# A change to a kernel

A Trainium2 kernel in Tile for eight cores. Each change is traced through the code before it is run; then its result is given, and at the end why.

## The inputs

From the reference program:

~~~python
D_MODEL = 2048
BATCH = 1
SEQ = 512
DEPTH = 1
W_CONV = D_MODEL // 2
CONV_GROUPS = 8
W_MLSTM = D_MODEL - W_CONV
N_HEADS_M = 4
HEAD_DIM_M = W_MLSTM // N_HEADS_M
CONV_WIDTH = 3
CHUNK = 64
D_FF = 5632
LN_EPS = 1e-5
HEAD_NORM_EPS = 1e-6
N_IN = 3 * W_CONV + 4 * W_MLSTM + 2 * N_HEADS_M
kernel_name = "hybrid_shortconv_mlstm_convffn_deepnorm"
_drawn_inputs = setup_float32
def setup_float32(seed: int = 0) -> dict:
    key = jax.random.key(0)
    ks = jax.random.split(key, 16)
    beta = (8 * DEPTH) ** -0.25
    nrm = jax.random.normal
    x = nrm(ks[0], (BATCH, SEQ, D_MODEL), jnp.float32)
    col_scale = jnp.ones((N_IN,), jnp.float32)
    col_scale = col_scale.at[2 * W_CONV:3 * W_CONV].set(beta)
    col_scale = col_scale.at[3 * W_CONV + 2 * W_MLSTM:3 * W_CONV + 3 * W_MLSTM].set(beta)
    w_in = nrm(ks[1], (DEPTH, D_MODEL, N_IN), jnp.float32) * (D_MODEL ** -0.5) * col_scale
    b_i = 0.1 * nrm(ks[2], (DEPTH, N_HEADS_M), jnp.float32)
    b_f = jnp.linspace(3.0, 6.0, N_HEADS_M, dtype=jnp.float32) + 0.1 * nrm(ks[3], (DEPTH, N_HEADS_M), jnp.float32)
    b_gates = jnp.concatenate([b_i, b_f], axis=-1)
    w_sc_conv = nrm(ks[4], (DEPTH, CONV_WIDTH, W_CONV), jnp.float32) * (CONV_WIDTH ** -0.5)
    mh_gain = 1.0 + 0.02 * nrm(ks[5], (DEPTH, W_MLSTM), jnp.float32)
    w_out = nrm(ks[6], (DEPTH, D_MODEL, D_MODEL), jnp.float32) * (D_MODEL ** -0.5) * beta
    ln1_g = 1.0 + 0.02 * nrm(ks[7], (DEPTH, D_MODEL), jnp.float32)
    ln1_b = 0.02 * nrm(ks[8], (DEPTH, D_MODEL), jnp.float32)
    w_up = nrm(ks[9], (DEPTH, D_MODEL, 2 * D_FF), jnp.float32) * (D_MODEL ** -0.5)
    w_ffn_conv = nrm(ks[10], (DEPTH, CONV_WIDTH, 2 * D_FF), jnp.float32) * (CONV_WIDTH ** -0.5)
    b_ffn_conv = 0.02 * nrm(ks[11], (DEPTH, 2 * D_FF), jnp.float32)
    w_down = nrm(ks[12], (DEPTH, D_FF, D_MODEL), jnp.float32) * (D_FF ** -0.5) * beta
    ln2_g = 1.0 + 0.02 * nrm(ks[13], (DEPTH, D_MODEL), jnp.float32)
    ln2_b = 0.02 * nrm(ks[14], (DEPTH, D_MODEL), jnp.float32)
    return {"x": x, "w_in": w_in, "b_gates": b_gates, "w_sc_conv": w_sc_conv,
            "mh_gain": mh_gain, "w_out": w_out, "ln1_g": ln1_g, "ln1_b": ln1_b,
            "w_up": w_up, "w_ffn_conv": w_ffn_conv, "b_ffn_conv": b_ffn_conv,
            "w_down": w_down, "ln2_g": ln2_g, "ln2_b": ln2_b}
def setup_float32(seed=0):
    import zlib
    import numpy as np
    out = dict(_drawn_inputs(seed))
    spreads = {}
    factors = {'mh_gain': 21.367,
     'ln1_g': 2.709,
     'ln1_b': 2.721,
     'b_ffn_conv': 6.774,
     'ln2_g': 7.7,
     'ln2_b': 7.74}
    for name, (base, spread) in spreads.items():
        noise = np.random.default_rng([zlib.crc32(name.encode()), seed]).standard_normal(out[name].shape)
        drawn = base * np.exp(spread * noise) if base else spread * noise
        out[name] = __import__('jax').numpy.asarray(drawn.astype(out[name].dtype))
    for name, factor in factors.items():
        out[name] = (out[name] * factor).astype(out[name].dtype)
    return out
def setup_inputs():
    return {k: jnp.asarray(v).astype(jnp.bfloat16) for k, v in setup_float32(0).items()}
~~~

## The kernel

This version passes the check below.

~~~python
from concourse import bass, mybir
from concourse.libnrt import (
    PhysicalAddress,
    TRN2_NUM_CORES_PER_NODE,
    get_dma_mask_from_physical,
    logical_to_physical_core_id,
)
S = 512
D = 2048
FF = 5632
ALPHA = 2.0 ** 0.25
LN_EPS = 1e-5
HN_EPS = 1e-6
GROUPS = [list(range(8))]
NODE = TRN2_NUM_CORES_PER_NODE
def input_shard_spec():
    c = ("core_a", "core_b", "hbm")
    return {
        "w_out": (None, None, c),
        "w_down": (None, None, c),
        "w_sc_conv": (None, None, c),
        "mh_gain": (None, c),
        "ln2_g": (None, c),
        "ln2_b": (None, c),
    }
def _partners(node_id_4):
    phys = [logical_to_physical_core_id(lg, node_id_4, trn_type="TRN2") for lg in range(NODE)]
    out = {}
    for lg, p in enumerate(phys):
        q = phys[lg ^ 1]
        out[p] = (q, get_dma_mask_from_physical(p, q))
    return out
def kernel(tc, ins, outs):
    nc = tc.nc
    bf = mybir.dt.bfloat16
    f32 = mybir.dt.float32
    A = mybir.ActivationFunctionType
    M = mybir.AluOpType
    E = mybir.EngineType
    ds = bass.ds
    pid = nc.partition_id()
    x, w_in, w_up, w_dn, w_out = ins["x"], ins["w_in"], ins["w_up"], ins["w_down"], ins["w_out"]
    same = _partners(0) == _partners(1)
    ctxs = []
    def enter(c):
        v = c.__enter__()
        ctxs.append(c)
        return v
    P = enter(tc.sbuf_pool(name="per", bufs=1))
    PS = enter(tc.psum_pool(name="ps", bufs=6))
    PT = enter(tc.psum_pool(name="pt", bufs=2))
    def mm_tile():
        return PS.tile([128, 512], f32, name="mm", tag="mm")
    CA = 256
    wua = P.tile([128, 2, 8, 2, CA], bf, name="wua")
    wub = P.tile([128, 2, 8, 2, 704 - CA], bf, name="wub")
    wuh = P.tile([128, 2, 8, 2, 64], bf, name="wuh")
    zg = [P.tile([128, 8, S], bf, name=f"zg{j}") for j in range(2)]
    prm = P.tile([128, 128], bf, name="prm")
    pf = P.tile([128, 80], f32, name="pf")
    gb = P.tile([128, 16, 2], bf, name="gb")
    own = P.tile([128, 2, 2], f32, name="own")
    idb = P.tile([128, 128], bf, name="idb")
    idf = P.tile([128, 128], f32, name="idf")
    onesf = P.tile([128, 128], f32, name="onesf")
    triu = P.tile([128, 128], f32, name="triu")
    mhalf = P.tile([128, 4], f32, name="mhalf")
    l2g = P.tile([128, 256], bf, name="l2g")
    l2b = P.tile([128, 256], bf, name="l2b")
    zb = P.tile([128, 2, S], bf, name="zb")
    x1a = P.tile([128, 2, S], bf, name="x1a")
    rbc = P.tile([128, S], f32, name="rbc")
    nbc = P.tile([128, S], f32, name="nbc")
    GB = P.tile([128, 11, 2], f32, name="GB")
    stg = P.tile([128, 8, 8], f32, name="stg")
    junk = P.tile([1, 4], f32, name="junk")
    early_cm = tc.sbuf_pool(name="early", bufs=1)
    EP = early_cm.__enter__()
    w1_cm = tc.sbuf_pool(name="wk1", bufs=2)
    W = w1_cm.__enter__()
    xT = EP.tile([128, 16, S], bf, name="xT")
    wo = EP.tile([128, 16, 256], bf, name="wo")
    ycv = EP.tile([128, 8, S], bf, name="ycv")
    yml = EP.tile([128, 8, S], bf, name="yml")
    mqk = EP.tile([128, 2, S], bf, name="mqk")
    pqk = EP.tile([128, 2, S], bf, name="pqk")
    vall = EP.tile([128, 2, 4, 128], bf, name="vall")
    onesb = EP.tile([128, 1], bf, name="onesb")
    win = EP.tile([128, 16, 7, 128], bf, name="win")
    wg = EP.tile([128, 16, 8], bf, name="wg")
    warm = EP.tile([128, S], bf, name="warm")
    head = pid // 2
    enter(tc.manual_schedule())
    nc.vector.memset(warm[:], 0.0)
    wir = w_in[0, :, 0:7168].rearrange("(k p) (j c) -> p k j c", p=128, j=7)
    def load_win(k0, kn, j):
        nc.sync.dma_start(out=win[:, k0:k0 + kn, j, :], in_=wir[:, k0:k0 + kn, j, ds(pid * 128, 128)])
    nc.gpsimd.memset(prm[:], 0.0)
    for c in range(4):
        for k in range(4 * c, 4 * c + 4):
            e = nc.sync if k % 4 == 1 else nc.scalar
            e.dma_start_transpose(out=xT[:, k, :], in_=x[0, :, k * 128:(k + 1) * 128])
        for j in (3, 4, 5):
            load_win(4 * c, 4, j)
        if c == 0:
            nc.sync.dma_start(out=wg[:], in_=w_in[0, :, 7168:7176].rearrange("(k p) c -> p k c", p=128))
    nc.vector.memset(onesf[:], 1.0)
    nc.vector.memset(mhalf[:], -0.5)
    nc.vector.memset(onesb[:], 1.0)
    nc.vector.memset(junk[:], 0.0)
    nc.scalar.activation(junk[:, 0:1], junk[:, 0:1], A.Softplus)
    q = nc.gpsimd
    nc.gpsimd.affine_select(out=idf[:], in_=onesf[:], pattern=[[1, 128]], compare_op=M.is_equal,
                            fill=0.0, base=0, channel_multiplier=-1)
    nc.gpsimd.affine_select(out=triu[:], in_=onesf[:], pattern=[[1, 128]], compare_op=M.is_ge,
                            fill=0.0, base=0, channel_multiplier=-1)
    bgt = P.tile([128, 8], bf, name="bgt")
    bg = P.tile([128, 2], f32, name="bg")
    q.dma_start(out=bgt[:], in_=ins["b_gates"][0:1, :].broadcast_to([128, 8]))
    wfc, bfc = ins["w_ffn_conv"], ins["b_ffn_conv"]
    q.dma_start(out=prm[44:47, :], in_=ins["w_sc_conv"][0])
    q.dma_start(out=prm[47:48, :], in_=ins["mh_gain"][0:1, :])
    q.dma_start(out=prm[48:64, :], in_=ins["ln1_g"][0].rearrange("(j c) -> j c", c=128))
    q.dma_start(out=prm[64:80, :], in_=ins["ln1_b"][0].rearrange("(j c) -> j c", c=128))
    for h, base in ((0, 0), (1, FF)):
        for t in range(3):
            q.dma_start(out=prm[h * 15 + t * 5:h * 15 + t * 5 + 5, :],
                        in_=wfc[0, t, ds(pid * 704 + base, 640)].rearrange("(j c) -> j c", c=128))
        q.dma_start(out=prm[30:33, h * 64:h * 64 + 64], in_=wfc[0, :, ds(pid * 704 + base + 640, 64)])
        q.dma_start(out=prm[33 + 5 * h:38 + 5 * h, :],
                    in_=bfc[0, ds(pid * 704 + base, 640)].rearrange("(j c) -> j c", c=128))
        q.dma_start(out=prm[43:44, h * 64:h * 64 + 64], in_=bfc[0:1, ds(pid * 704 + base + 640, 64)])
    q.dma_start(out=l2g[:], in_=ins["ln2_g"][0:1, :].broadcast_to([128, 256]))
    q.dma_start(out=l2b[:], in_=ins["ln2_b"][0:1, :].broadcast_to([128, 256]))
    nc.vector.tensor_copy(idb[:], idf[:])
    wt = PS.tile([128, S], f32, name="mm", tag="mm")
    for _ in range(6):
        nc.tensor.matmul(wt[:], lhsT=warm[:, 0:128], rhs=warm[:], start=True, stop=True)
    for j in (1, 2, 0, 6):
        for c in range(2):
            load_win(8 * c, 8, j)
    wor = w_out[0].rearrange("(k p) c -> p k c", p=128)
    for k in range(0, 16, 4):
        nc.sync.dma_start(out=wo[:, k:k + 4, :], in_=wor[:, k:k + 4, :])
    wur = w_up[0].rearrange("(r j p) f -> p j r f", j=2, p=128)
    def load_up(t, c0, cn, j, st_):
        for r in range(0, 8, st_):
            for h, base in ((0, 0), (1, FF)):
                nc.sync.dma_start(out=t[:, j, r:r + st_, h, :],
                                  in_=wur[:, j, r:r + st_, ds(pid * 704 + base + c0, cn)])
    load_up(wua, 0, CA, 0, 2)
    load_up(wua, 0, CA, 1, 2)
    load_up(wub, CA, 704 - CA, 0, 1)
    cc_cm = tc.collective(replica_groups=GROUPS,
                          shared_outs=[ycv[:], yml[:], zg[0][:], zg[1][:], pqk[:], vall[:], stg[:]], sems=7)
    qp, kp, vp = mm_tile(), mm_tile(), mm_tile()
    gp = PT.tile([128, 4, 8], f32, name="tp", tag="tp")
    nc.tensor.matmul(gp[:].rearrange("p b c -> p (b c)"), lhsT=warm[:, 0:128], rhs=warm[:, 0:32], start=True, stop=False)
    for k in range(16):
        for t, j in ((qp, 3), (kp, 4), (vp, 5)):
            nc.tensor.matmul(t[:], lhsT=win[:, k, j, :], rhs=xT[:, k, :], start=(k == 0), stop=(k == 15))
        for b in range(4):
            nc.tensor.matmul(gp[:, b, :], lhsT=xT[:, k, b * 128:(b + 1) * 128], rhs=wg[:, k, :],
                             start=False, stop=(k == 15 and b == 3))
    vT = W.tile([128, S], bf, name="vT", bufs=1)
    gs = W.tile([128, 4, 8], f32, name="gs", bufs=1)
    nc.scalar.mul(mqk[:, 0, :], qp[:], 1.0 / 16.0)
    nc.vector.tensor_copy(vT[:], vp[:])
    nc.vector.tensor_copy(bg[:, 0:1], bgt[:, ds(head, 1)])
    nc.vector.tensor_scalar(bg[:, 1:2], bgt[:, ds(head + 4, 1)], -1.0, None, op0=M.mult)
    nc.vector.tensor_copy(gs[:], gp[:])
    nc.scalar.copy(mqk[:, 1, :], kp[:])
    def proj(j, mids={}):
        t = mm_tile()
        for k in range(16):
            if k in mids:
                mids[k]()
            nc.tensor.matmul(t[:], lhsT=win[:, k, j, :], rhs=xT[:, k, :], start=(k == 0), stop=(k == 15))
        return t
    xdone = W.tile([128, 16], bf, name="xdone", bufs=1)
    nc.gpsimd.tensor_copy(xdone[:], xT[:, :, 0])
    cc = cc_cm.__enter__()
    sems = cc.sems
    npeer = bin(_partners(0)[0][1]).count("1")
    def pair_send(dst_ap, src_ap, sem):
        for arm in tc.SwitchCoreId([E.Pool], n=NODE if same else 4 * NODE):
            dst, mask = _partners(arm.node_id_4 & 1)[arm.pa.phys]
            pa = PhysicalAddress.from_phys(dst)
            cc.remote_dma(dst_ap, src_ap, remote_sem=sem, pid=pa.pnc, routing_id=pa.rid, dma_engine_mask=mask)
        cc.wait_inc(sem, npeer, acquire=[dst_ap])
    pair_send(pqk[:], mqk[:], sems[0])
    sp_ = W.tile([128, 4], f32, name="sp_", bufs=1)
    pre = W.tile([128, 4], f32, name="pre", bufs=1)
    acol = W.tile([128, 4], f32, name="acol", bufs=1)
    nF = W.tile([128, 4], f32, name="nF", bufs=1)
    dga = W.tile([128, 4, 128], f32, name="dga", bufs=1)
    Mb = W.tile([128, S], f32, name="Mb", bufs=1)
    nc.scalar.activation(sp_[:], gs[:, :, ds(head + 4, 1)].rearrange("p b o -> p (b o)"), A.Softplus, scale=-1.0, bias=bg[:, 1:2])
    nc.scalar.activation(junk[:, 0:1], junk[:, 0:1], A.Exp)
    nc.vector.memset(pre[:, 0:1], 0.0)
    nc.vector.tensor_tensor_scan(pre[:, 1:4], sp_[:, 0:3], sp_[:, 0:3], 0.0, op0=M.add, op1=M.bypass)
    vtp = PT.tile([128, S], bf, name="tp", tag="tp")
    Fp = PT.tile([128, 4], f32, name="tp", tag="tp")
    def mid_v():
        for b in range(4):
            nc.tensor.transpose(vtp[:, b * 128:(b + 1) * 128], vT[:, b * 128:(b + 1) * 128], idb[:])
    def mid_F():
        nc.tensor.matmul(Fp[:], lhsT=triu[:], rhs=sp_[:], start=True, stop=False)
        nc.tensor.matmul(Fp[:], lhsT=onesf[:], rhs=pre[:], start=False, stop=True)
        nc.vector.scalar_tensor_tensor(acol[:], gs[:, :, ds(head, 1)].rearrange("p b o -> p (b o)"), bg[:, 0:1], Fp[:],
                                       op0=M.add, op1=M.add)
        for b in range(4):
            nc.vector.tensor_scalar(dga[:, b, :], idf[:], acol[:, b:b + 1], None, op0=M.mult)
        nc.vector.tensor_copy(nF[:], Fp[:])
        nc.vector.tensor_copy(vall[:, 0], vtp[:].rearrange("p (b e) -> p b e", b=4))
    abp = mm_tile()
    def mid_ab():
        for b in range(4):
            nc.tensor.matmul(abp[:, b * 128:(b + 1) * 128], lhsT=onesf[:], rhs=dga[:, b, :], start=True, stop=True)
        nc.vector.tensor_tensor_scan(Mb[:], abp[:], dga[:].rearrange("p b c -> p (b c)"), 0.0, op0=M.max, op1=M.bypass)
    ccp = proj(1, {4: mid_v, 6: mid_F, 13: mid_ab})
    pair_send(vall[:, 1], vall[:, 0], sems[6])
    cc_sb = W.tile([128, S], bf, name="ccsb", bufs=1)
    nc.scalar.copy(cc_sb[:], ccp[:])
    Dms = []
    for b in range(4):
        n = S - 128 * b
        Dm = W.tile([128, n], f32, name=f"Dm{b}", bufs=1)
        nc.scalar.activation(Dm[:, 0:n], Mb[:, b * 128:S], A.Exp, bias=acol[:, b:b + 1], scale=-1.0)
        nc.gpsimd.affine_select(out=Dm[:, 0:128], in_=Dm[:, 0:128], pattern=[[1, 128]], compare_op=M.is_ge,
                                fill=0.0, base=0, channel_multiplier=-1)
        Dms.append(Dm)
    mx = W.tile([128, 4, 128], f32, name="mx", tag="fa", bufs=3)
    emn = W.tile([128, 4], f32, name="emn", bufs=1)
    nc.gpsimd.tensor_tensor(mx[:], Mb[:].rearrange("p (b c) -> p b c", b=4), idf[:].unsqueeze(1).to_broadcast([128, 4, 128]), op=M.mult)
    ptp = PT.tile([128, 80], bf, name="tp", tag="tp")
    def mid_p():
        nc.tensor.transpose(ptp[:], prm[0:80, :], idb[0:80, 0:80])
        nc.scalar.copy(pf[:], ptp[:])
    chp = proj(2, {8: mid_p})
    nc.gpsimd.tensor_copy(gb[:].rearrange("p k two -> p two k"), pf[:, 48:80].rearrange("p (two k) -> p two k", two=2))
    nc.gpsimd.tensor_copy(own[:, 0, :], pf[:, ds(48 + 2 * pid, 2)])
    nc.gpsimd.tensor_copy(own[:, 1, :], pf[:, ds(64 + 2 * pid, 2)])
    ch = W.tile([128, S + 2], bf, name="ch", bufs=1)
    nc.gpsimd.memset(ch[:, 0:2], 0.0)
    sps = [mm_tile(), mm_tile(), mm_tile()]
    spo = [sps[0][:, 0:512], sps[1][:, 0:384], sps[2][:, 0:256], sps[2][:, 256:384]]
    for b in range(4):
        nc.tensor.matmul(spo[b], lhsT=mqk[:, 1, b * 128:(b + 1) * 128], rhs=mqk[:, 0, b * 128:S], start=True, stop=False)
        nc.tensor.matmul(spo[b], lhsT=pqk[:, 1, b * 128:(b + 1) * 128], rhs=pqk[:, 0, b * 128:S], start=False, stop=True)
    nc.vector.tensor_tensor(ch[:, 2:S + 2], chp[:], cc_sb[:], op=M.mult)
    t0 = W.tile([128, S], f32, name="t0", tag="fa", bufs=3)
    t1 = W.tile([128, S], f32, name="t1", tag="fa", bufs=3)
    nc.scalar.activation(t0[:], ch[:, 2:S + 2], A.Copy, scale=pf[:, 46:47])
    ST = []
    for b in range(4):
        n = S - 128 * b
        st = W.tile([128, n], bf, name=f"st{b}", bufs=1)
        nc.vector.tensor_tensor(st[:, 0:n], spo[b], Dms[b][:, 0:n], op=M.mult)
        ST.append(st)
    nc.vector.scalar_tensor_tensor(t1[:], ch[:, 1:S + 1], pf[:, 45:46], t0[:], op0=M.mult, op1=M.add)
    nc.vector.scalar_tensor_tensor(t0[:], ch[:, 0:S], pf[:, 44:45], t1[:], op0=M.mult, op1=M.add)
    xo = W.tile([128, 2, S], bf, name="xo", bufs=1)
    nc.gpsimd.tensor_copy(xo[:], xT[:, ds(pid * 2, 2), :])
    xg = W.tile([128, 2, S], f32, name="xg", bufs=1)
    for j in range(2):
        nc.gpsimd.tensor_scalar(xg[:, j, :], xo[:, j, :], own[:, 0, j:j + 1], ALPHA, op0=M.mult, op1=M.mult)
    mc = W.tile([128, 4], f32, name="mc", bufs=1)
    nc.vector.tensor_reduce(mc[:], mx[:], axis=mybir.AxisListType.X, op=M.add)
    nc.vector.tensor_tensor(mc[:], nF[:], mc[:], op=M.subtract)
    nc.scalar.activation(emn[:], mc[:], A.Exp)
    hg2 = W.tile([128, 1], f32, name="hg2", bufs=1)
    nc.vector.tensor_scalar(hg2[:], pf[:, 47:48], 0.5, None, op0=M.mult)
    hn = W.tile([128, 4, 128], bf, name="hn", bufs=1)
    dnp = PT.tile([128, 4], f32, name="tp", tag="tp")
    nps = [mm_tile(), mm_tile()]
    mv = W.tile([128, 4, 2], f32, name="mv", bufs=1)
    def mid_num():
        for b in range(4):
            npz = nps[b // 2][:, (b % 2) * 256:(b % 2) * 256 + 256]
            for s in range(b + 1):
                nc.tensor.matmul(npz.rearrange("p (h e) -> p h e", h=2), lhsT=ST[s][:, (b - s) * 128:(b - s + 1) * 128],
                                 rhs=vall[:, :, s, :], start=(s == 0), stop=(s == b))
            for s in range(b + 1):
                nc.tensor.matmul(dnp[:, b:b + 1], lhsT=ST[s][:, (b - s) * 128:(b - s + 1) * 128], rhs=onesb[:],
                                 start=(s == 0), stop=(s == b))
    cbp = proj(0, {6: mid_num})
    for b in range(4):
        bs = W.tile([128, 6], f32, name="bs")
        nc.vector.bn_stats(bs[:], nps[b // 2][:, (b % 2) * 256:(b % 2) * 256 + 256])
        nc.vector.bn_aggr(mv[:, b, :], bs[:])
    dn_ = W.tile([128, 4, 4], f32, name="dn", bufs=1)
    nc.vector.scalar_tensor_tensor(dn_[:, 1], dnp[:], -1.0, emn[:], op0=M.mult, op1=M.max)
    nc.vector.tensor_tensor(dn_[:, 0], dnp[:], dn_[:, 1], op=M.max)
    nc.vector.reciprocal(dn_[:, 1], dn_[:, 0])
    nc.vector.tensor_tensor(dn_[:, 2], mv[:, :, 1], dn_[:, 1], op=M.mult)
    nc.vector.tensor_tensor(dn_[:, 2], dn_[:, 2], dn_[:, 1], op=M.mult)
    nc.vector.tensor_scalar(dn_[:, 2], dn_[:, 2], HN_EPS, None, op0=M.add)
    nc.gpsimd.tensor_tensor(dn_[:, 3], dn_[:, 2], mhalf[:], op=M.pow)
    ymine = W.tile([128, S], bf, name="ymine", bufs=1)
    nc.vector.tensor_tensor(ymine[:], cbp[:], t0[:], op=M.mult)
    cc.remote_dma_broadcast_einops(ycv[:], ymine[:], remote_sem=sems[1], repeat="R p f -> S p R f")
    cc.wait_inc(sems[1], 16, acquire=[ycv[:]])
    nc.vector.tensor_tensor(dn_[:, 3], dn_[:, 3], dn_[:, 1], op=M.mult)
    for b in range(4):
        nc.vector.tensor_scalar(hn[:, b, :], nps[b // 2][:, (b % 2) * 256:(b % 2) * 256 + 128], mv[:, b, 0:1],
                                dn_[:, 3, b:b + 1], op0=M.subtract, op1=M.mult)
    htp = PT.tile([128, S], bf, name="tp", tag="tp")
    def mid_h():
        for b in range(4):
            nc.tensor.transpose(htp[:, b * 128:(b + 1) * 128], hn[:, b, :], idb[:])
    op_ = proj(6, {14: mid_h})
    th = W.tile([128, S], f32, name="th", tag="fa", bufs=3)
    nc.scalar.activation(th[:], op_[:], A.Tanh, scale=0.5)
    nc.scalar.activation(junk[:, 1:2], junk[:, 1:2], A.Silu)
    hgs = W.tile([128, S], f32, name="hgs", tag="fa", bufs=3)
    nc.vector.tensor_scalar(hgs[:], htp[:], hg2[:], None, op0=M.mult)
    ymm = W.tile([128, S], bf, name="ymm", bufs=1)
    nc.vector.scalar_tensor_tensor(ymm[:], th[:], 1.0, hgs[:], op0=M.add, op1=M.mult)
    cc.remote_dma_broadcast_einops(yml[:], ymm[:], remote_sem=sems[2], repeat="R p f -> S p R f")
    cc.wait_inc(sems[2], 16, acquire=[yml[:]])
    zp = [mm_tile(), mm_tile()]
    def zmm(j, half, src):
        for r in range(8):
            nc.tensor.matmul(zp[j][:], lhsT=wo[:, 8 * half + r, j * 128:(j + 1) * 128], rhs=src[:, r, :],
                             start=(half == 0 and r == 0), stop=(half == 1 and r == 7))
    def w_mm(out, i, j, r, rhs, start, stop):
        if i < 10:
            c = (i // 2) * 128
            w = wua[:, j, r, i % 2, c:c + 128] if c < CA else wub[:, j, r, i % 2, c - CA:c - CA + 128]
            nc.tensor.matmul(out, lhsT=w, rhs=rhs, start=start, stop=stop)
        else:
            nc.tensor.matmul(out, lhsT=wuh[:, j, r].rearrange("p h c -> p (h c)"), rhs=rhs, start=start, stop=stop)
    gbp = PS.tile([128, 11, 2], f32, name="mm", tag="mm")
    gbw = mm_tile()
    def gb_mm(i, js=(0, 1)):
        for j in js:
            for r in range(8):
                w_mm(gbp[:, i, :], i, j, r, gb[:, 2 * r + j, :], j == 0 and r == 0, j == 1 and r == 7)
    gb_mm(0)
    gb_mm(1)
    zmm(0, 0, ycv)
    zmm(1, 0, ycv)
    gb_mm(2)
    gb_mm(3)
    stp = PT.tile([128, 4, 2], f32, name="tp", tag="tp")
    zs = [W.tile([128, S], bf, name=f"zs{j}", bufs=1) for j in range(2)]
    sq = [W.tile([128, S], bf, name=f"sq{j}", bufs=1) for j in range(2)]
    for j in range(2):
        zmm(j, 1, yml)
        nc.vector.scalar_tensor_tensor(zs[j][:], zp[j][:], own[:, 0, j:j + 1], xg[:, j, :], op0=M.mult, op1=M.add)
        cc.remote_dma_broadcast_einops(zg[j][:], zs[j][:], remote_sem=sems[3 + j], repeat="R p f -> S p R f")
        cc.wait_inc(sems[3 + j], 16, acquire=[zg[j][:]])
        nc.vector.scalar_tensor_tensor(zb[:, j, :], xo[:, j, :], ALPHA, zp[j][:], op0=M.mult, op1=M.add)
        nc.scalar.activation(sq[j][:], zb[:, j, :], A.Square)
    nc.vector.memset(wub[:, 1, 0, :, 0:1], 0.0)
    load_up(wub, CA, 704 - CA, 1, 1)
    for _ in range(4):
        nc.tensor.matmul(gbw[:], lhsT=wo[:, 0, 0:128], rhs=ycv[:, 0, :], start=True, stop=True)
    for b in range(4):
        for o in range(2):
            for j in range(2):
                src = sq[j][:] if o else zb[:, j, :]
                nc.tensor.matmul(stp[:, b, o:o + 1], lhsT=src[:, b * 128:(b + 1) * 128], rhs=onesb[:],
                                 start=(j == 0), stop=(j == 1))
    sts = W.tile([128, 8], f32, name="sts", bufs=1)
    nc.vector.tensor_copy(sts[:], stp[:].rearrange("p b o -> p (b o)"))
    cc.remote_dma_broadcast_einops(stg[:], sts[:], remote_sem=sems[5], repeat="R p f -> S p R f")
    cc.wait_inc(sems[5], 16, acquire=[stg[:]])
    cc_cm.__exit__(None, None, None)
    w1_cm.__exit__(None, None, None)
    early_cm.__exit__(None, None, None)
    L_cm = tc.sbuf_pool(name="late", bufs=1)
    L = L_cm.__enter__()
    w2_cm = tc.sbuf_pool(name="wk2", bufs=2)
    W = w2_cm.__enter__()
    hg = [L.tile([128, 8, S], bf, name=f"hg{i}") for i in range(5)]
    wd = L.tile([128, 8, 5, 256], bf, name="wd")
    wdh = L.tile([128, 4, 256], bf, name="wdh")
    hh = L.tile([128, 8, S], bf, name="hh")
    st2g = L.tile([128, 4, 8, 6], f32, name="st2g")
    yog = [L.tile([128, 8, 256], bf, name=f"yog{b}") for b in range(4)]
    cc_cm = tc.collective(replica_groups=GROUPS,
                          shared_outs=[t[:] for t in hg] + [hh[0:64], st2g[:]] + [t[:] for t in yog], sems=14)
    wdr = w_dn[0].rearrange("(r f) c -> f r c", r=8)
    for h in range(2):
        nc.sync.dma_start(out=wdh[64 * h:64 * h + 64], in_=wdr[640:704].rearrange("f (r h) c -> f h r c", h=2)[:, h])
    for j in range(5):
        for r in range(0, 8, 4):
            nc.sync.dma_start(out=wd[:, r:r + 4, j, :], in_=wdr[j * 128:(j + 1) * 128, r:r + 4])
    ups = {}
    gq = [(gi, j, r) for gi in (10, 5, 4, 7, 6, 9, 8) for j in range(2) for r in range(8)]
    def up_mm(i, js=(0, 1), ng=0):
        for j in js:
            for r in range(8):
                w_mm(ups[i][:], i, j, r, zg[j][:, r, :], j == 0 and r == 0, j == 1 and r == 7)
                for _ in range(ng):
                    if gq:
                        gi, gj, gr = gq.pop(0)
                        w_mm(gbp[:, gi, :], gi, gj, gr, gb[:, 2 * gr + gj, :], gj == 0 and gr == 0, gj == 1 and gr == 7)
    for i in (1, 0, 3, 2):
        ups[i] = mm_tile()
        up_mm(i, (0,))
    nc.scalar.copy(GB[:, 0:4, :], gbp[:, 0:4, :])
    tot = W.tile([128, 4, 2], f32, name="tot", bufs=1)
    nc.vector.tensor_reduce(tot[:].rearrange("p b o -> p (b o)"), stg[:].rearrange("p r c -> p c r"),
                            axis=mybir.AxisListType.X, op=M.add)
    mu = W.tile([128, 4], f32, name="mu", bufs=1)
    v1 = W.tile([128, 4], f32, name="v1", bufs=1)
    v2 = W.tile([128, 4], f32, name="v2", bufs=1)
    rs = W.tile([128, 4, 2], f32, name="rs", bufs=1)
    nc.vector.tensor_scalar(mu[:], tot[:, :, 0], 1.0 / D, None, op0=M.mult)
    nc.vector.tensor_tensor(v1[:], mu[:], mu[:], op=M.mult)
    nc.vector.scalar_tensor_tensor(v2[:], tot[:, :, 1], 1.0 / D, v1[:], op0=M.mult, op1=M.subtract)
    nc.vector.tensor_scalar(v2[:], v2[:], 0.0, LN_EPS, op0=M.max, op1=M.add)
    nc.gpsimd.tensor_tensor(rs[:, :, 0], v2[:], mhalf[:], op=M.pow)
    nc.vector.scalar_tensor_tensor(rs[:, :, 1], mu[:], -1.0, rs[:, :, 0], op0=M.mult, op1=M.mult)
    dgs = {}
    for o in range(2):
        for b in range(4):
            dg = W.tile([128, 128], f32, name="dg", bufs=8)
            nc.vector.tensor_scalar(dg[:], idf[:], rs[:, b, o:o + 1], None, op0=M.mult)
            dgs[b, o] = dg
    up_mm(1, (1,))
    for o, t in ((0, rbc), (1, nbc)):
        bp = PT.tile([128, S], f32, name="tp", tag="tp")
        for b in range(4):
            nc.tensor.matmul(bp[:, b * 128:(b + 1) * 128], lhsT=onesf[:], rhs=dgs[b, o][:], start=True, stop=True)
        nc.scalar.copy(t[:], bp[:])
    cc = cc_cm.__enter__()
    sems = cc.sems
    ub = [L.tile([128, S + 2], bf, name=f"u{i}") for i in range(3)]
    for u in ub:
        nc.gpsimd.memset(u[:, 0:2], 0.0)
    accs = {}
    nbs = {}
    us = {}
    cnt = [0]
    def tap(i):
        return [pf[:, t * 5 + i // 2 + 15 * (i % 2):][:, 0:1] if i < 10 else pf[:, 30 + t:31 + t] for t in range(3)]
    def nbias(i):
        nb = W.tile([128, S], bf, name="nb")
        nc.gpsimd.tensor_scalar(nb[:], nbc[:], GB[:, i, 0:1], GB[:, i, 1:2], op0=M.mult, op1=M.add)
        nbs[i] = nb
    def s1(i):
        tt = W.tile([128, S], bf, name="tt")
        nc.vector.tensor_tensor(tt[:], ups[i][:], rbc[:], op=M.mult)
        u = ub[cnt[0] % 3]
        cnt[0] += 1
        nc.vector.tensor_tensor(u[:, 2:S + 2], tt[:], nbs[i][:], op=M.add)
        bc = pf[:, 33 + 5 * (i % 2) + i // 2:][:, 0:1] if i < 10 else pf[:, 43:44]
        a0 = W.tile([128, S], bf, name="a0")
        nc.scalar.activation(a0[:], u[:, 2:S + 2], A.Identity, scale=tap(i)[2], bias=bc)
        b1 = W.tile([128, S], bf, name="b1")
        nc.scalar.activation(b1[:], u[:, 1:S + 1], A.Copy, scale=tap(i)[1])
        us[i] = (u, a0, b1)
    def s3(i):
        u, a0, b1 = us[i]
        a1 = W.tile([128, S], bf, name="a1")
        nc.vector.tensor_tensor(a1[:], b1[:], a0[:], op=M.add)
        a2 = W.tile([128, S], bf, name="a2", bufs=4)
        nc.vector.scalar_tensor_tensor(a2[:], u[:, 0:S], tap(i)[0], a1[:], op0=M.mult, op1=M.add)
        accs[i] = a2
    sgs = {}
    def g1(i):
        sg = W.tile([128, S], bf, name="sg")
        if i == 10:
            nc.scalar.activation(sg[0:64, :], accs[10][64:128, :], A.Silu)
        else:
            nc.scalar.activation(sg[:], accs[i][:], A.Silu)
        sgs[i] = sg
    def g2(i):
        h = W.tile([128, S], bf, name="h")
        if i == 10:
            nc.vector.tensor_tensor(h[0:64, :], sgs[i][0:64, :], accs[10][0:64, :], op=M.mult)
            cc.remote_dma_broadcast_einops(hh[0:64], h[0:64, :], remote_sem=sems[5], repeat="R p f -> S p R f")
            cc.wait_inc(sems[5], 16, acquire=[hh[0:64]])
            hv = hh[:].rearrange("p (r h) f -> p h r f", h=2)
            nc.sync.dma_start(out=hv[64:128, 0], in_=hv[0:64, 1])
        else:
            jt = i // 2
            nc.vector.tensor_tensor(h[:], sgs[i][:], accs[i - 1][:], op=M.mult)
            cc.remote_dma_broadcast_einops(hg[jt][:], h[:], remote_sem=sems[jt], repeat="R p f -> S p R f")
            cc.wait_inc(sems[jt], 16, acquire=[hg[jt][:]])
    def resid(j):
        xt = W.tile([128, S], f32, name="xt", bufs=1)
        nc.vector.tensor_tensor(xt[:], zb[:, j, :], rbc[:], op=M.mult)
        nc.vector.tensor_tensor(xt[:], xt[:], nbc[:], op=M.add)
        nc.vector.tensor_scalar(xt[:], xt[:], own[:, 0, j:j + 1], own[:, 1, j:j + 1], op0=M.mult, op1=M.add)
        nc.vector.tensor_scalar(x1a[:, j, :], xt[:], ALPHA, None, op0=M.mult)
    for j in range(2):
        nc.vector.tensor_copy(wuh[:, j], wub[:, j, :, :, 640 - CA:704 - CA])
    seq = (1, 0, 3, 2, 10, 5, 4, 7, 6, 9, 8)
    nbias(1)
    for n_, i in enumerate(seq):
        nxt = seq[n_ + 1] if n_ + 1 < len(seq) else None
        if 0 < n_ < 4:
            up_mm(i, (1,), 5)
            if n_ == 3:
                nc.scalar.copy(GB[:, 4:11, :], gbp[:, 4:11, :])
        elif n_ >= 4:
            ups[i] = mm_tile()
            up_mm(i)
        s1(i)
        if nxt is not None:
            nbias(nxt)
        s3(i)
        if i % 2 or i == 10:
            g1(i)
        if i % 2 == 0:
            g2(i if i == 10 else i + 1)
        if i in (7, 6):
            resid(7 - i)
    dps = [mm_tile() for _ in range(4)]
    def dn_res(b):
        for j in range(2):
            nc.tensor.matmul(dps[b][:, j * 128:(j + 1) * 128], lhsT=x1a[:, j, b * 128:(b + 1) * 128], rhs=idb[:],
                             start=False, stop=False)
    def dn(b, jt, last=False):
        for r in range(8):
            if jt == 5:
                if r % 2 == 0:
                    nc.tensor.matmul(dps[b][:, 0:256], lhsT=hh[:, r, b * 128:(b + 1) * 128], rhs=wdh[:, r // 2, :],
                                     start=False, stop=False)
            else:
                nc.tensor.matmul(dps[b][:, 0:256], lhsT=hg[jt][:, r, b * 128:(b + 1) * 128], rhs=wd[:, r, jt, :],
                                 start=(jt == 0 and r == 0), stop=(last and r == 7))
    def fin_a(b):
        bs = W.tile([128, 6], f32, name="bs2")
        nc.vector.bn_stats(bs[:], dps[b][:, 0:256])
        cc.remote_dma_broadcast_einops(st2g[:, b], bs[:], remote_sem=sems[6 + b], repeat="R p f -> S p R f")
        cc.wait_inc(sems[6 + b], 16, acquire=[st2g[:, b]])
    def fin_b(b):
        mv = W.tile([128, 2], f32, name="mv2")
        nc.vector.bn_aggr(mv[:], st2g[:, b].rearrange("p r c -> p (r c)"))
        v = W.tile([128, 1], f32, name="v3")
        nc.vector.tensor_scalar(v[:], mv[:, 1:2], LN_EPS, None, op0=M.add)
        nc.gpsimd.tensor_tensor(v[:], v[:], mhalf[:, 0:1], op=M.pow)
        y = W.tile([128, 256], f32, name="yo1")
        nc.vector.scalar_tensor_tensor(y[:], dps[b][:, 0:256], mv[:, 0:1], l2g[:], op0=M.subtract, op1=M.mult)
        yo = W.tile([128, 256], bf, name="yo")
        nc.vector.scalar_tensor_tensor(yo[:], y[:], v[:], l2b[:], op0=M.mult, op1=M.add)
        cc.remote_dma_broadcast_einops(yog[b][:], yo[:], remote_sem=sems[10 + b], repeat="R p f -> S p R f")
        cc.wait_inc(sems[10 + b], 16, acquire=[yog[b][:]])
        for r in range(0, 8, 4):
            nc.sync.dma_start(out=outs[0][0, b * 128:(b + 1) * 128, r * 256:(r + 4) * 256].rearrange("p (r c) -> p r c", r=4),
                              in_=yog[b][:, r:r + 4])
    for b in (0, 1):
        dn(b, 0)
        dn_res(b)
        for jt in (5, 1, 2, 3):
            dn(b, jt)
    dn(0, 4, True)
    fin_a(0)
    dn(1, 4, True)
    fin_a(1)
    fin_b(0)
    fin_b(1)
    for b in (2, 3):
        dn(b, 0)
        dn_res(b)
        for jt in (5, 1, 2, 3):
            dn(b, jt)
        dn(b, 4, True)
        fin_a(b)
        fin_b(b)
    cc_cm.__exit__(None, None, None)
    w2_cm.__exit__(None, None, None)
    L_cm.__exit__(None, None, None)
    for c in reversed(ctxs):
        c.__exit__(None, None, None)
~~~

## The check

Each version is built for the chip and then run in the instruction-level simulator with its race detector on. The run must end, and the outputs must be finite and agree with the reference within bounds. A version can fail by a data race, a semaphore race, a deadlock, NaN or inf, wrong values, a read of memory that it has not written, or a refusal by the build. The simulator fills memory that was never written with NaN and refuses most reads of bytes that still belong to an earlier tile. Tile gives a tile its slot at its first write; tiles of one tag take their slots in the order in which the code first writes them, while other ready work may be reordered; a deadlock over slots is found when the kernel is built.

## Change 1, to the kernel above

~~~diff
--- before.py
+++ after.py
@@ -93,17 +93,16 @@
     enter(tc.manual_schedule())
     nc.vector.memset(warm[:], 0.0)
     wir = w_in[0, :, 0:7168].rearrange("(k p) (j c) -> p k j c", p=128, j=7)
-    def load_win(k0, kn, j):
-        nc.sync.dma_start(out=win[:, k0:k0 + kn, j, :], in_=wir[:, k0:k0 + kn, j, ds(pid * 128, 128)])
+    def load_win(k0, kn, j, e=nc.sync):
+        e.dma_start(out=win[:, k0:k0 + kn, j, :], in_=wir[:, k0:k0 + kn, j, ds(pid * 128, 128)])
     nc.gpsimd.memset(prm[:], 0.0)
     for c in range(4):
         for k in range(4 * c, 4 * c + 4):
-            e = nc.sync if k % 4 == 1 else nc.scalar
-            e.dma_start_transpose(out=xT[:, k, :], in_=x[0, :, k * 128:(k + 1) * 128])
-        for j in (3, 4, 5):
-            load_win(4 * c, 4, j)
+            nc.sync.dma_start_transpose(out=xT[:, k, :], in_=x[0, :, k * 128:(k + 1) * 128])
+        for j in (3, 4, 5, 1):
+            load_win(4 * c, 4, j, nc.scalar)
         if c == 0:
-            nc.sync.dma_start(out=wg[:], in_=w_in[0, :, 7168:7176].rearrange("(k p) c -> p k c", p=128))
+            nc.scalar.dma_start(out=wg[:], in_=w_in[0, :, 7168:7176].rearrange("(k p) c -> p k c", p=128))
     nc.vector.memset(onesf[:], 1.0)
     nc.vector.memset(mhalf[:], -0.5)
     nc.vector.memset(onesb[:], 1.0)
@@ -136,7 +135,7 @@
     wt = PS.tile([128, S], f32, name="mm", tag="mm")
     for _ in range(6):
         nc.tensor.matmul(wt[:], lhsT=warm[:, 0:128], rhs=warm[:], start=True, stop=True)
-    for j in (1, 2, 0, 6):
+    for j in (2, 0, 6):
         for c in range(2):
             load_win(8 * c, 8, j)
     wor = w_out[0].rearrange("(k p) c -> p k c", p=128)
@@ -153,11 +152,11 @@
     load_up(wub, CA, 704 - CA, 0, 1)
     cc_cm = tc.collective(replica_groups=GROUPS,
                           shared_outs=[ycv[:], yml[:], zg[0][:], zg[1][:], pqk[:], vall[:], stg[:]], sems=7)
-    qp, kp, vp = mm_tile(), mm_tile(), mm_tile()
+    qp, kp, vp, ccp = mm_tile(), mm_tile(), mm_tile(), mm_tile()
     gp = PT.tile([128, 4, 8], f32, name="tp", tag="tp")
     nc.tensor.matmul(gp[:].rearrange("p b c -> p (b c)"), lhsT=warm[:, 0:128], rhs=warm[:, 0:32], start=True, stop=False)
     for k in range(16):
-        for t, j in ((qp, 3), (kp, 4), (vp, 5)):
+        for t, j in ((qp, 3), (kp, 4), (vp, 5), (ccp, 1)):
             nc.tensor.matmul(t[:], lhsT=win[:, k, j, :], rhs=xT[:, k, :], start=(k == 0), stop=(k == 15))
         for b in range(4):
             nc.tensor.matmul(gp[:, b, :], lhsT=xT[:, k, b * 128:(b + 1) * 128], rhs=wg[:, k, :],
@@ -218,10 +217,14 @@
         for b in range(4):
             nc.tensor.matmul(abp[:, b * 128:(b + 1) * 128], lhsT=onesf[:], rhs=dga[:, b, :], start=True, stop=True)
         nc.vector.tensor_tensor_scan(Mb[:], abp[:], dga[:].rearrange("p b c -> p (b c)"), 0.0, op0=M.max, op1=M.bypass)
-    ccp = proj(1, {4: mid_v, 6: mid_F, 13: mid_ab})
-    pair_send(vall[:, 1], vall[:, 0], sems[6])
+    ptp = PT.tile([128, 80], bf, name="tp", tag="tp")
+    def mid_p():
+        nc.tensor.transpose(ptp[:], prm[0:80, :], idb[0:80, 0:80])
+        nc.scalar.copy(pf[:], ptp[:])
     cc_sb = W.tile([128, S], bf, name="ccsb", bufs=1)
     nc.scalar.copy(cc_sb[:], ccp[:])
+    chp = proj(2, {4: mid_v, 6: mid_F, 12: mid_p, 13: mid_ab})
+    pair_send(vall[:, 1], vall[:, 0], sems[6])
     Dms = []
     for b in range(4):
         n = S - 128 * b
@@ -233,11 +236,6 @@
     mx = W.tile([128, 4, 128], f32, name="mx", tag="fa", bufs=3)
     emn = W.tile([128, 4], f32, name="emn", bufs=1)
     nc.gpsimd.tensor_tensor(mx[:], Mb[:].rearrange("p (b c) -> p b c", b=4), idf[:].unsqueeze(1).to_broadcast([128, 4, 128]), op=M.mult)
-    ptp = PT.tile([128, 80], bf, name="tp", tag="tp")
-    def mid_p():
-        nc.tensor.transpose(ptp[:], prm[0:80, :], idb[0:80, 0:80])
-        nc.scalar.copy(pf[:], ptp[:])
-    chp = proj(2, {8: mid_p})
     nc.gpsimd.tensor_copy(gb[:].rearrange("p k two -> p two k"), pf[:, 48:80].rearrange("p (two k) -> p two k", two=2))
     nc.gpsimd.tensor_copy(own[:, 0, :], pf[:, ds(48 + 2 * pid, 2)])
     nc.gpsimd.tensor_copy(own[:, 1, :], pf[:, ds(64 + 2 * pid, 2)])
@@ -245,10 +243,12 @@
     nc.gpsimd.memset(ch[:, 0:2], 0.0)
     sps = [mm_tile(), mm_tile(), mm_tile()]
     spo = [sps[0][:, 0:512], sps[1][:, 0:384], sps[2][:, 0:256], sps[2][:, 256:384]]
-    for b in range(4):
+    def mid_sc():
+      for b in range(4):
         nc.tensor.matmul(spo[b], lhsT=mqk[:, 1, b * 128:(b + 1) * 128], rhs=mqk[:, 0, b * 128:S], start=True, stop=False)
         nc.tensor.matmul(spo[b], lhsT=pqk[:, 1, b * 128:(b + 1) * 128], rhs=pqk[:, 0, b * 128:S], start=False, stop=True)
     nc.vector.tensor_tensor(ch[:, 2:S + 2], chp[:], cc_sb[:], op=M.mult)
+    cbp = proj(0, {12: mid_sc})
     t0 = W.tile([128, S], f32, name="t0", tag="fa", bufs=3)
     t1 = W.tile([128, S], f32, name="t1", tag="fa", bufs=3)
     nc.scalar.activation(t0[:], ch[:, 2:S + 2], A.Copy, scale=pf[:, 46:47])
@@ -265,6 +265,10 @@
     xg = W.tile([128, 2, S], f32, name="xg", bufs=1)
     for j in range(2):
         nc.gpsimd.tensor_scalar(xg[:, j, :], xo[:, j, :], own[:, 0, j:j + 1], ALPHA, op0=M.mult, op1=M.mult)
+    ymine = W.tile([128, S], bf, name="ymine", bufs=1)
+    nc.vector.tensor_tensor(ymine[:], cbp[:], t0[:], op=M.mult)
+    cc.remote_dma_broadcast_einops(ycv[:], ymine[:], remote_sem=sems[1], repeat="R p f -> S p R f")
+    cc.wait_inc(sems[1], 16, acquire=[ycv[:]])
     mc = W.tile([128, 4], f32, name="mc", bufs=1)
     nc.vector.tensor_reduce(mc[:], mx[:], axis=mybir.AxisListType.X, op=M.add)
     nc.vector.tensor_tensor(mc[:], nF[:], mc[:], op=M.subtract)
@@ -284,7 +288,7 @@
             for s in range(b + 1):
                 nc.tensor.matmul(dnp[:, b:b + 1], lhsT=ST[s][:, (b - s) * 128:(b - s + 1) * 128], rhs=onesb[:],
                                  start=(s == 0), stop=(s == b))
-    cbp = proj(0, {6: mid_num})
+    op_ = proj(6, {8: mid_num})
     for b in range(4):
         bs = W.tile([128, 6], f32, name="bs")
         nc.vector.bn_stats(bs[:], nps[b // 2][:, (b % 2) * 256:(b % 2) * 256 + 256])
@@ -297,10 +301,6 @@
     nc.vector.tensor_tensor(dn_[:, 2], dn_[:, 2], dn_[:, 1], op=M.mult)
     nc.vector.tensor_scalar(dn_[:, 2], dn_[:, 2], HN_EPS, None, op0=M.add)
     nc.gpsimd.tensor_tensor(dn_[:, 3], dn_[:, 2], mhalf[:], op=M.pow)
-    ymine = W.tile([128, S], bf, name="ymine", bufs=1)
-    nc.vector.tensor_tensor(ymine[:], cbp[:], t0[:], op=M.mult)
-    cc.remote_dma_broadcast_einops(ycv[:], ymine[:], remote_sem=sems[1], repeat="R p f -> S p R f")
-    cc.wait_inc(sems[1], 16, acquire=[ycv[:]])
     nc.vector.tensor_tensor(dn_[:, 3], dn_[:, 3], dn_[:, 1], op=M.mult)
     for b in range(4):
         nc.vector.tensor_scalar(hn[:, b, :], nps[b // 2][:, (b % 2) * 256:(b % 2) * 256 + 128], mv[:, b, 0:1],
@@ -309,16 +309,9 @@
     def mid_h():
         for b in range(4):
             nc.tensor.transpose(htp[:, b * 128:(b + 1) * 128], hn[:, b, :], idb[:])
-    op_ = proj(6, {14: mid_h})
     th = W.tile([128, S], f32, name="th", tag="fa", bufs=3)
     nc.scalar.activation(th[:], op_[:], A.Tanh, scale=0.5)
     nc.scalar.activation(junk[:, 1:2], junk[:, 1:2], A.Silu)
-    hgs = W.tile([128, S], f32, name="hgs", tag="fa", bufs=3)
-    nc.vector.tensor_scalar(hgs[:], htp[:], hg2[:], None, op0=M.mult)
-    ymm = W.tile([128, S], bf, name="ymm", bufs=1)
-    nc.vector.scalar_tensor_tensor(ymm[:], th[:], 1.0, hgs[:], op0=M.add, op1=M.mult)
-    cc.remote_dma_broadcast_einops(yml[:], ymm[:], remote_sem=sems[2], repeat="R p f -> S p R f")
-    cc.wait_inc(sems[2], 16, acquire=[yml[:]])
     zp = [mm_tile(), mm_tile()]
     def zmm(j, half, src):
         for r in range(8):
@@ -338,9 +331,16 @@
             for r in range(8):
                 w_mm(gbp[:, i, :], i, j, r, gb[:, 2 * r + j, :], j == 0 and r == 0, j == 1 and r == 7)
     gb_mm(0)
+    zmm(0, 0, ycv)
+    mid_h()
+    hgs = W.tile([128, S], f32, name="hgs", tag="fa", bufs=3)
+    nc.vector.tensor_scalar(hgs[:], htp[:], hg2[:], None, op0=M.mult)
+    ymm = W.tile([128, S], bf, name="ymm", bufs=1)
+    nc.vector.scalar_tensor_tensor(ymm[:], th[:], 1.0, hgs[:], op0=M.add, op1=M.mult)
+    cc.remote_dma_broadcast_einops(yml[:], ymm[:], remote_sem=sems[2], repeat="R p f -> S p R f")
+    cc.wait_inc(sems[2], 16, acquire=[yml[:]])
+    zmm(1, 0, ycv)
     gb_mm(1)
-    zmm(0, 0, ycv)
-    zmm(1, 0, ycv)
     gb_mm(2)
     gb_mm(3)
     stp = PT.tile([128, 4, 2], f32, name="tp", tag="tp")
@@ -439,7 +439,7 @@
     def tap(i):
         return [pf[:, t * 5 + i // 2 + 15 * (i % 2):][:, 0:1] if i < 10 else pf[:, 30 + t:31 + t] for t in range(3)]
     def nbias(i):
-        nb = W.tile([128, S], bf, name="nb")
+        nb = W.tile([128, S], bf, name="nb", bufs=3)
         nc.gpsimd.tensor_scalar(nb[:], nbc[:], GB[:, i, 0:1], GB[:, i, 1:2], op0=M.mult, op1=M.add)
         nbs[i] = nb
     def s1(i):
@@ -482,18 +482,26 @@
             nc.vector.tensor_tensor(h[:], sgs[i][:], accs[i - 1][:], op=M.mult)
             cc.remote_dma_broadcast_einops(hg[jt][:], h[:], remote_sem=sems[jt], repeat="R p f -> S p R f")
             cc.wait_inc(sems[jt], 16, acquire=[hg[jt][:]])
-    def resid(j):
-        xt = W.tile([128, S], f32, name="xt", bufs=1)
-        nc.vector.tensor_tensor(xt[:], zb[:, j, :], rbc[:], op=M.mult)
-        nc.vector.tensor_tensor(xt[:], xt[:], nbc[:], op=M.add)
-        nc.vector.tensor_scalar(xt[:], xt[:], own[:, 0, j:j + 1], own[:, 1, j:j + 1], op0=M.mult, op1=M.add)
-        nc.vector.tensor_scalar(x1a[:, j, :], xt[:], ALPHA, None, op0=M.mult)
+    xt = [W.tile([128, S], f32, name=f"xt{j}", bufs=1) for j in range(2)]
+    rq = []
+    for j in range(2):
+        rq += [lambda j=j: nc.gpsimd.tensor_tensor(xt[j][:], zb[:, j, :], rbc[:], op=M.mult),
+               lambda j=j: nc.gpsimd.tensor_tensor(xt[j][:], xt[j][:], nbc[:], op=M.add),
+               lambda j=j: nc.gpsimd.tensor_scalar(xt[j][:], xt[j][:], own[:, 0, j:j + 1], own[:, 1, j:j + 1], op0=M.mult, op1=M.add),
+               lambda j=j: nc.gpsimd.tensor_scalar(x1a[:, j, :], xt[j][:], ALPHA, None, op0=M.mult)]
     for j in range(2):
         nc.vector.tensor_copy(wuh[:, j], wub[:, j, :, :, 640 - CA:704 - CA])
     seq = (1, 0, 3, 2, 10, 5, 4, 7, 6, 9, 8)
     nbias(1)
+    nbias(0)
+    def tail_(i):
+        s3(i)
+        if i % 2 or i == 10:
+            g1(i)
+        elif i % 2 == 0:
+            g2(i + 1)
     for n_, i in enumerate(seq):
-        nxt = seq[n_ + 1] if n_ + 1 < len(seq) else None
+        prev = seq[n_ - 1] if n_ else None
         if 0 < n_ < 4:
             up_mm(i, (1,), 5)
             if n_ == 3:
@@ -502,15 +510,19 @@
             ups[i] = mm_tile()
             up_mm(i)
         s1(i)
-        if nxt is not None:
-            nbias(nxt)
-        s3(i)
-        if i % 2 or i == 10:
-            g1(i)
-        if i % 2 == 0:
-            g2(i if i == 10 else i + 1)
-        if i in (7, 6):
-            resid(7 - i)
+        for m_ in {2: (), 3: (4, 5)}.get(n_, (n_ + 2,)):
+            if m_ < len(seq):
+                nbias(seq[m_])
+        if prev is not None and prev != 9:
+            tail_(prev)
+        if prev == 5:
+            g2(10)
+        for _ in range(2):
+            if n_ >= 3 and rq:
+                rq.pop(0)()
+        if i == 9:
+            tail_(9)
+    tail_(8)
     dps = [mm_tile() for _ in range(4)]
     def dn_res(b):
         for j in range(2):
~~~

### Trace

1. The hunks in order.
   - Loads: `load_win` gains a queue argument. All `xT` transposes go to sync. `win` j=3,4,5,1 and `wg` go to scalar, and j=1 leaves the later loop.
   - `ccp` joins the q/k/v loop (tag `mm`).
   - `ptp`/`mid_p` move up. `chp = proj(2)` takes all four mids, and `cc_sb` comes first.
   - `mid_sc` runs inside `cbp = proj(0)`. The `ymine` send (`sems[1]`) moves earlier.
   - `op_ = proj(6)` carries `mid_num`. `mid_h`, `hgs`, `ymm` and the `yml` send sit between the two ycv `zmm` calls.
   - Late: `nb` gets 3 buffers, `resid` becomes eight Pool lambdas on `xt0`/`xt1`, and `tail_` delays `s3/g1/g2`.

2. Are all `win` bytes written before use? The c loop loads k=0..3, 4..7, 8..11, 12..15 for j=3,4,5,1, and `(2, 0, 6)` loads the rest in two halves of 8. The products use j=1 for ccp, 2 for chp, 0 for cbp, 6 for op_. All seven planes are written. `ds(pid * 128, 128)` is now evaluated on the scalar queue; `gs[:, :, ds(head + 4, 1)]` is already an ACT operand with a pid-derived offset. A plain DMA may issue from ACT, as the Trainium skill states in its DMA page.

3. Do the transposes meet the remote traffic, or each other? One queue now issues them, so there is a single transposing stream. `nc.gpsimd.tensor_copy(xdone[:], xT[:, :, 0])` reads every k and still precedes `cc_cm.__enter__()` on Pool, so the dependence on all 16 is kept.

4. Do the six `mm` slots deadlock? First-write order, up to gbw: wt, qp, kp, vp, ccp, chp, abp, cbp, sps (three), op_, nps (two), gbp, zp (two), gbw.
   - abp needs only wt's matmuls done. Although abp's `mm_tile()` is called before chp's, chp is written at k=0 and abp at k=13.
   - cbp needs qp, read by the `mqk` mul. sps need kp, vp and ccp, read by copies emitted before.
   - op_ needs abp, read by Mb's scan.
   - nps[0] needs chp, read by the `ch` multiply, whose inputs are chp and `cc_sb`. nps[1] needs sps[0], read by the first ST product on Vector; cbp is freed later, by `ymine`. Ahead of `ymine` Vector holds the ST products, which need sps (written at k=12 of `proj(0)`), and the taps. None needs nps.
   - gbp and zp[0] need the ST reads, and zp[1] needs cbp, read by `ymine`. gbw needs the tanh on op_.
   No cycle appears.

5. And the two `tp` slots? Order: gp, vtp, Fp, ptp, dnp, htp, stp. Fp takes gp's slot after `gs`. ptp takes Fp's after `nF`, which `mid_F` emits at k=6 while ptp is written at k=12. dnp and htp take vtp's and ptp's between them, after the `vall[:, 0]` copy and the `pf` copy; stp takes dnp's after the `dn_` reads. The `pf` copy on ACT sits behind `cc_sb` and the softplus, none waiting on later PE work. Closed.

6. Does accumulation survive the interleaving? The PSUM page of the Trainium skill says a starting matmul clears a whole bank's bits in the written quadrants. Each mid writes tiles other than the running proj's, hence other banks. In sps[2], the b=2 group ends before b=3 starts. In gbp each group finishes before the next begins; `zmm` and `mid_h` between `gb_mm(0)` and `gb_mm(1)` write other tiles.

7. Could the earlier `sems[1]` wait stall Pool in a ring across cores? Pool now sends `ymine` and waits before `dn_[:, 3]`'s pow. `ymine` needs cbp, t0 and prior Vector work, and Pool's own earlier `xo`, `xg`. No core needs the pow to send ymine. The pow then frees hn, `mid_h`, `ymm`, and the `sems[2]` send follows. PE waits on ycv in `zmm(0, 0, ycv)` before `mid_h`, and ycv depends only on ymine sends. Each semaphore keeps one send and one wait of 16. `vall` is still sent after `mid_F` writes it, and `mid_num` reads `vall[:, :, s, :]` after its acquire.

8. Tag `fa`, three slots: mx, t0, t1, th, hgs. th takes t1's, freed by the last tap, emitted earlier; hgs takes t0's, whose last reader `ymine` is now earlier still. No wait turns back.

9. Is every `nbs[i]` written before `s1(i)`? Before the loop: 1, 0. n=0 adds 3, n=1 adds 2, n=2 none, n=3 adds 10 and 5, n=4 adds 4, through n=8 which adds 8. Is GB ready for 10 and 5? Pops total 3 × 8 × 5 = 120 against 7 × 16 = 112 entries, so gbp is full by n=3, and the copy of `GB[:, 4:11, :]` precedes those calls. With three slots, nb2 reuses nb1 after `s1(1)`; nb10 and nb5 reuse read ones.

10. The delayed tail by hand:
   - n=1: s1(0), s3(1), g1(1). n=2: s1(3), s3(0), g2(1). n=4: s1(10), s3(2), g2(3). n=5: s3(10), g1(10). n=6: s1(4), s3(5), g1(5), g2(10). n=7: s3(4), g2(5).
   - n=9: s1(9), s3(6), g2(7), s3(9), g1(9). n=10: s1(8), with prev 9 skipped; then `tail_(8)`: s3(8), g2(9).
   Every index passes once. Two a0 and two b1 slots suffice: at trip n+2 the tile of n has been read by s3 in n+1. Three `ub` rows also cover this. a2 with four slots: a2(6) reuses a2(10), last read by g2(10) at n=6, before n=9. sg with two: sg5 reuses sg3 after g2(3), sg7 reuses sg10. Closed.

11. Are the Pool residual lambdas legal and complete? Operands zb, rbc, nbc, own, xt and x1a are all SBUF, so the GpSimd ban on PSUM is not touched. `j=j` fixes the index. Eight entries pop two per trip at n=3..6, so x1a is whole before `dn_res`; the arithmetic matches `resid`. Pool waits in g2 depend on peers' sends alone. Tile tracks the dependences between consecutive Pool instructions.

12. Space: late growth is 1,024 B for nb plus 2,048 B for the second xt. Persistent is about 77.6 KB, L about 92 KB, W about 31 KB, near 201,000 B against about 208 KiB. It fits.

13. Forecast: nothing found. The riskiest new access is nps[1] reusing an earlier tile's bank, closed by the Vector reads emitted ahead of `op_ = proj(6, {8: mid_num})`. The remaining doubt is an ordering rule inside the collective builder that the lines do not show. A pass is expected.

Verdict before the run: it passes the check (chance of passing: 88 in 100).

### Result

The version passed the check.

## Why change 1 passed

A near version read memory that it had not written, or went out of bounds:

~~~text
concourse.bass_interp.WorkerFailure: Worker process crashed during simulation: 1 (exit code 1), 2 (exit code 1), 3 (exit code 1), 4 (exit code 1), 5 (exit code 1), 6 (exit code 1), 7 (exit code 1), 8 (exit code 1)
Worker 1 raised RuntimeError: Attempt to read data for sbuf tensor GB_130 (id: 26) accessed memory that's uninitialized
(The other workers' errors are in this exception's `raised`, and on stderr.)
~~~

From that version to this one:

~~~diff
--- before.py
+++ after.py
@@ -440,5 +440,5 @@
         return [pf[:, t * 5 + i // 2 + 15 * (i % 2):][:, 0:1] if i < 10 else pf[:, 30 + t:31 + t] for t in range(3)]
     def nbias(i):
-        nb = W.tile([128, S], bf, name="nb")
+        nb = W.tile([128, S], bf, name="nb", bufs=3)
         nc.gpsimd.tensor_scalar(nb[:], nbc[:], GB[:, i, 0:1], GB[:, i, 1:2], op0=M.mult, op1=M.add)
         nbs[i] = nb
@@ -511,6 +511,7 @@
             up_mm(i)
         s1(i)
-        if n_ + 2 < len(seq):
-            nbias(seq[n_ + 2])
+        for m_ in {2: (), 3: (4, 5)}.get(n_, (n_ + 2,)):
+            if m_ < len(seq):
+                nbias(seq[m_])
         if prev is not None and prev != 9:
             tail_(prev)
~~~

The tightest point is the early issue of `nbias`. `GB` is filled in two parts: `nc.scalar.copy(GB[:, 0:4, :], gbp[:, 0:4, :])` before the loop, and `nc.scalar.copy(GB[:, 4:11, :], gbp[:, 4:11, :])` in trip `n_ == 3`, after three `up_mm(i, (1,), 5)` calls have drained `gq` (120 pop attempts for 112 entries). `seq[4]` is 10, the first index whose columns lie in the second part.

The near version ran `nbias(seq[n_ + 2])` on every trip with `n_ + 2 < len(seq)`. At `n_ = 2` that is `nbias(10)`, which reads `GB[:, 10, 0:1]` and `GB[:, 10, 1:2]` one trip before their only writer is emitted. Tile orders a read behind earlier writes, so nothing held it back. The message names `GB_130` as uninitialized; it gives no column, but the read of column 10 is the only `GB` read that the code emits before its write.

`{2: (), 3: (4, 5)}.get(n_, (n_ + 2,))` issues nothing at trip 2 and both 10 and 5 at trip 3, below the copy. In the starting kernel, `nbias(nxt)` first reached 10 at `n_ = 3`, after the same copy. The deciding rule, that a read needs an earlier write in program order, comes from the code and the message.

On a chip. No chip run of this version is shown, and a pass in the simulator leaves that open.

The trace in hindsight. Step 9 decided it: its list of `nbias` calls, 120 pops against 112 entries, and the copy placed before 10 and 5 recount correctly.

Step 7 is false in "Pool now sends `ymine` and waits before `dn_[:, 3]`'s pow": `cc.wait_inc` by default executes nothing and holds no engine; later accesses to `ycv` wait. Step 11 is false in "Pool waits in g2 depend on peers' sends alone": `cc.wait_inc` holds no engine there, and the send of `h` waits for Vector's product. Step 7's "one wait of 16" for each semaphore also overlooks `pair_send`: `sems[0]` and `sems[6]` wait for `npeer`, whose value the lines do not show. None of these changes the finding.

Step 13 ranked `nps[1]` on an earlier tile's bank as riskiest, while the near version's run shows that the `GB` read was the exposed place. Its open doubt about "an ordering rule inside the collective builder" was a guess; the build and run raised nothing there.

To carry over. When a software-pipelined loop issues a helper more trips ahead, find the first index whose data is written inside the loop, and check that the writing line comes before that call in emitted order.
